# A change to a kernel

A Trainium2 kernel in raw Bass. Each change is traced through the code before it is run; then its result is given, and at the end why.

## The inputs

From the reference program:

~~~python
D_MODEL = 1024
BATCH = 1
SEQ = 256
DEPTH = 2
HEAD_DIM = 64
N_Q_HEADS = 8
N_KV_HEADS = 2
GQA_GROUP = N_Q_HEADS // N_KV_HEADS
ATTN_WIDTH = N_Q_HEADS * HEAD_DIM
KV_WIDTH = N_KV_HEADS * HEAD_DIM
WINDOW = 128
BLOCK = 128
CONV_WIDTH = D_MODEL - ATTN_WIDTH
CONV_KERNEL = 31
IN_PROJ_WIDTH = ATTN_WIDTH + 2 * KV_WIDTH + 2 * CONV_WIDTH
D_FF_DENSE = 2816
N_EXPERTS = 8
TOP_K = 2
D_FF_EXPERT = 3584
N_DENSE = (DEPTH + 1) // 2
N_MOE = DEPTH // 2
NORM_EPS = 1e-6
kernel_name = "hybrid_swa_sink_conformer_moe"
_drawn_inputs = setup_inputs
def setup_inputs(seed: int = 0) -> dict:
    key = jax.random.key(seed)
    ks = jax.random.split(key, 24)
    f32 = jnp.float32
    nrm = lambda k, shape, scale: jax.random.normal(k, shape, f32) * scale
    return {
        "x": nrm(ks[0], (BATCH, SEQ, D_MODEL), 1.0),
        "attn_norm_g": 1.0 + nrm(ks[1], (DEPTH, D_MODEL), 0.02),
        "w_in": nrm(ks[2], (DEPTH, D_MODEL, IN_PROJ_WIDTH), D_MODEL ** -0.5),
        "q_norm_g": 1.0 + nrm(ks[3], (DEPTH, HEAD_DIM), 0.02),
        "k_norm_g": 1.0 + nrm(ks[4], (DEPTH, HEAD_DIM), 0.02),
        "sinks": nrm(ks[5], (DEPTH, N_Q_HEADS), 0.5),
        "conv_w": nrm(ks[6], (DEPTH, CONV_KERNEL, CONV_WIDTH), CONV_KERNEL ** -0.5),
        "conv_b": nrm(ks[7], (DEPTH, CONV_WIDTH), 0.02),
        "conv_ln_g": 1.0 + nrm(ks[8], (DEPTH, CONV_WIDTH), 0.02),
        "conv_ln_b": nrm(ks[9], (DEPTH, CONV_WIDTH), 0.02),
        "w_out": nrm(ks[10], (DEPTH, D_MODEL, D_MODEL), D_MODEL ** -0.5),
        "ffn_norm_g": 1.0 + nrm(ks[11], (DEPTH, D_MODEL), 0.02),
        "dense_w_gate": nrm(ks[12], (N_DENSE, D_MODEL, D_FF_DENSE), D_MODEL ** -0.5),
        "dense_w_up": nrm(ks[13], (N_DENSE, D_MODEL, D_FF_DENSE), D_MODEL ** -0.5),
        "dense_w_down": nrm(ks[14], (N_DENSE, D_FF_DENSE, D_MODEL), D_FF_DENSE ** -0.5),
        "w_router": nrm(ks[15], (N_MOE, D_MODEL, N_EXPERTS), D_MODEL ** -0.5),
        "moe_w_gate": nrm(ks[16], (N_MOE, N_EXPERTS, D_MODEL, D_FF_EXPERT), D_MODEL ** -0.5),
        "moe_w_up": nrm(ks[17], (N_MOE, N_EXPERTS, D_MODEL, D_FF_EXPERT), D_MODEL ** -0.5),
        "moe_w_down": nrm(ks[18], (N_MOE, N_EXPERTS, D_FF_EXPERT, D_MODEL), D_FF_EXPERT ** -0.5),
    }
def setup_inputs(seed=0):
    import zlib
    import numpy as np
    out = dict(_drawn_inputs(seed))
    spreads = {}
    factors = {'q_norm_g': 3.058, 'k_norm_g': 5.324, 'sinks': 2.879}
    for name, (base, spread) in spreads.items():
        noise = np.random.default_rng([zlib.crc32(name.encode()), seed]).standard_normal(out[name].shape)
        drawn = base * np.exp(spread * noise) if base else spread * noise
        out[name] = __import__('jax').numpy.asarray(drawn.astype(out[name].dtype))
    for name, factor in factors.items():
        out[name] = (out[name] * factor).astype(out[name].dtype)
    return out
~~~

## The kernel

This version passes the check below. Parts that the changes do not touch are left out, as marked.

~~~python
from contextlib import ExitStack
import concourse.bass as bass
from concourse import mybir
F32 = mybir.dt.float32
F32R = mybir.dt.float32r
I32 = mybir.dt.int32
ALU = mybir.AluOpType
ACT = mybir.ActivationFunctionType
AX = mybir.AxisListType
P = 128
WINDOW = 128
RAW_RING = 6
# ... lines 13 to 15 left out
def hybrid_trunk(nc, x, attn_norm_g, w_in, q_norm_g, k_norm_g, sinks, conv_w, conv_b, conv_ln_g,
                 conv_ln_b, w_out, ffn_norm_g, dense_w_gate, dense_w_up, dense_w_down,
                 w_router, moe_w_gate, moe_w_up, moe_w_down, out):
    _, S, D = x.shape
    L, _, IN_W = w_in.shape
    HD = q_norm_g.shape[1]
    NH = sinks.shape[1]
    TAPS, CW = conv_w.shape[1], conv_w.shape[2]
    AW = NH * HD
    KVW = (IN_W - AW - 2 * CW) // 2
# ... lines 26 to 28 left out
    NB = S // P
    KC = D // P
# ... lines 31 to 38 stand in the diff
    EG = EFF // 512
    S_FRONT = [0, FRONT_SLOTS + 3 * DG]
    S_DENSE = FRONT_SLOTS
    S_MOE = S_FRONT[1] + FRONT_SLOTS
# ... lines 43 to 47 left out
    with ExitStack() as ctx:
        def sb(name, shape, dt=F32):
            return ctx.enter_context(nc.sbuf_tensor(name, shape, dt))
        def sem(name):
            return ctx.enter_context(nc.semaphore(name))
        raw = sb("raw", [P, RAW_RING, SLOT])
# ... lines 54 to 76 stand in the diff
        ss = sb("ss", [P, 4, NB])
# ... lines 78 to 84 left out
        wr = sb("wr", [P, KC, NE])
# ... lines 86 to 109 left out
        ps = ctx.enter_context(nc.psum_tensor("ps", [P, 8, 512], F32))
# ... lines 111 to 118 stand in the diff
        q_n = h_flat[:, 0:NB * AW].rearrange("p (b n) -> p b n", b=NB)
        q_sq = h_flat[:, D:D + NB * AW].rearrange("p (b n) -> p b n", b=NB)
        ln_sq = sig
        ln_sd = h_flat[:, D:D + S]
        ln_r = h_flat[:, D + S:D + 2 * S]
        k_sq = work_a[:, 0:NB * KVW].rearrange("p (b n) -> p b n", b=NB)
# ... lines 125 to 133 stand in the diff
        onehot = work_b[:, 0:NB * NE * P].rearrange("p (b e c) -> p b e c", b=NB, e=NE)
        hT_plain = work_a[:, 0:KC * S].rearrange("p (k t) -> p k t", k=KC)
# ... lines 136 to 148 stand in the diff
        w_high_done = sem("w_high_done")
        w_low_done = sem("w_low_done")
        w_used = sem("w_used")
        pool_consts = sem("pool_consts")
        dve_consts = sem("dve_consts")
        prm_turned = sem("prm_turned")
        prm_ready = sem("prm_ready")
# ... lines 156 to 158 left out
        h_done = sem("h_done")
        h_turned = sem("h_turned")
        hT_high_done = sem("hT_high_done")
# ... lines 162 to 170 stand in the diff
        qk_rms_done = sem("qk_rms_done")
        qk_step = sem("qk_step")
        qk_turned = sem("qk_turned")
        qkT_done = sem("qkT_done")
        scored = sem("scored")
        biased = sem("biased")
# ... lines 177 to 184 left out
        cat_high_done = sem("cat_high_done")
        cat_low_done = sem("cat_low_done")
        ln_sum = sem("ln_sum")
        ln_step = sem("ln_step")
        ln_sq_done = sem("ln_sq_done")
        ln_sd_done = sem("ln_sd_done")
        silu_c = sem("silu_c")
        x_added = sem("x_added")
# ... lines 193 to 213 left out
        zeros_stored = sem("zeros_stored")
# ... lines 215 to 218 left out
        w_in_v = w_in.rearrange("l (k p) n -> l p k n", p=P)
# ... lines 220 to 223 left out
        eg_v = moe_w_gate.rearrange("o e (k p) f -> (o e) p k f", p=P)
        eu_v = moe_w_up.rearrange("o e (k p) f -> (o e) p k f", p=P)
# ... lines 226 to 228 left out
        VAL, GATE = AW + 2 * KVW, AW + 2 * KVW + CW
# ... lines 230 to 240 left out
        def head_place(h):
            return h % 2 * (NH // 2) + h // 2
# ... lines 243 to 248 left out
        def _(sp):
            def load(s, src, k, i=None, per=0):
                if s >= RAW_RING:
                    sp.wait_ge(w_low_done, at(i, per, s - RAW_RING + 1))
                if i is not None:
                    sp.sem_inc(slot_claimed, 1)
# ... lines 255 to 275 stand in the diff
                for j in range(2):
                    load(s + j, ed_v[e, :, 4 * g + 2 * j:4 * g + 2 * j + 2, :], 2, i, per)
            def expert_steps(s, experts, following, i, per):
                groups = [(e, g) for e in experts for g in range(EG)]
                for n, (e, g) in enumerate(groups):
                    after = groups[n + 1] if n + 1 < len(groups) else following
                    if after is not None:
                        gate_up(s + 6 * n, *after, i, per)
                    down(s + 6 * n + (4 if after is not None else 0), e, g, i, per)
# ... lines 285 to 304 stand in the diff
                    dense_down(S_DENSE + 4 + 3 * u, i * 4 + 2 * u, i)
            dense_down(S_DENSE + 3 * DG - 1, 2 * (DG - 1))
# ... lines 307 to 313 stand in the diff
            with sp.Fori(0, NE // 2 - 1) as i:
                expert_steps(S_MOE + 4, (i * 2, i * 2 + 1), (i * 2 + 2, 0), i, PAIR)
            expert_steps(S_MOE + 4 + (NE // 2 - 1) * PAIR, (NE - 2, NE - 1), None, None, 0)
            overflow_passes(sp, passes_in_all(sp), one_pass)
            for t in range(NB):
                sp.wait_ge(combined, 2 * t + 2)
                sp.dma_start(out_v[:, t, :], xr[:, t, :]).then_inc(out_stored, 16)
            sp.wait_ge(out_stored, 16 * NB)
        @block.gpsimd
        def _(pool):
# ... lines 324 to 343 left out
                               pattern=[[-1, 2 * P]], channel_multiplier=1).then_inc(pool_consts, 1)
# ... lines 345 to 358 stand in the diff
            pool.memset(cacc[:, :, :], 0.0).then_inc(pool_consts, 1)
            pool.wait_ge(pool_consts, 13)
            for m in range(MAX_OVER):
                pool.dma_start(y_dram[(NE + m) * P:(NE + m + 1) * P, :], cacc[:, :, :].rearrange("p c t -> p (c t)")).then_inc(zeros_stored, 16)
            pool.wait_ge(zeros_stored, 16 * MAX_OVER)
# ... lines 364 to 382 left out
        def _(act):
            def high(s, i=None, per=0):
                act.wait_ge(landed[s % RAW_RING], at(i, per // RAW_RING * 16, 16 * (s // RAW_RING + 1)))
                if s >= PART_RING:
                    act.wait_ge(w_used, at(i, per, s - PART_RING + 1))
                act.activation(w_part[0][:, s % PART_RING, :], raw[:, s % RAW_RING, :], ACT.Copy).then_inc(w_high_done, 1)
            def norm(q, slots, split=True):
                for b in range(NB):
# ... lines 391 to 394 left out
                    act.activation(h_td[:, b, :], xr[:, b, :], ACT.Square, accum_out=ss[:, q, b:b + 1]).then_inc(sq_done, 1)
                    act.wait_ge(sq_done, 2 * q + b + 1)
                    act.activation(rms[:, q, b:b + 1], ss[:, q, b:b + 1], ACT.Sqrt, scale=1.0 / D, bias=eps_t[:, :]).then_inc(rms_done, 1)
                for j in range(KC // 2):
# ... lines 399 to 401 left out
                    src = ps[:, j, :].rearrange("p (k t) -> p k t", k=2)
                    if split:
# ... lines 404 to 422 stand in the diff
                    norm(0, (0, 1))
                    high(2)
# ... lines 425 to 491 stand in the diff
                load_table(ACT.Sqrt)
            def gather_high(i, per, e):
                for j in range(2):
                    act.wait_ge(gathered, at(i, 2 * per, 2 * e + j + 1))
                    act.activation(xg[0][:, 4 * j:4 * j + 4, e % 2, :], ps[:, (3, 6)[j], :].rearrange("p (k c) -> p k c", k=4), ACT.Copy).then_inc(xg_high_done, 1)
# ... lines 497 to 571 left out
        def _(dve):
# ... lines 573 to 577 left out
            def low(s, i=None, per=0):
                dve.wait_ge(w_high_done, at(i, per, s + 1))
                r, q = s % RAW_RING, s % PART_RING
                dve.tensor_tensor(w_part[1][:, q, :], raw[:, r, :], w_part[0][:, q, :], ALU.subtract).then_inc(w_low_done, 1)
            def norm(q, slots, split=True):
                if q > 0:
                    for b in range(NB):
                        if b == 0:
# ... lines 586 to 592 stand in the diff
                    dve.wait_ge(gain_loaded[q % 2], 16 * (q // 2 + 1))
                    dve.scalar_tensor_tensor(out=h_td[:, b, :], in0=xr[:, b, :], scalar=rstd[:, q, b:b + 1],
                                             in1=gnorm[:, q % 2, :], op0=ALU.mult, op1=ALU.mult).then_inc(h_done, 1)
                if split:
                    for j in range(KC // 2):
# ... lines 598 to 600 left out
                        dve.tensor_tensor(hT[1][:, 2 * j:2 * j + 2, :], ps[:, j, :].rearrange("p (k t) -> p k t", k=2),
                                          hT[0][:, 2 * j:2 * j + 2, :], ALU.subtract).then_inc(hT_low_done, 1)
# ... lines 603 to 630 stand in the diff
                dve.tensor_scalar(mx[:, t, :], mx[:, t, :], -1.0, None, ALU.mult).then_inc(max_done, 1)
            def normalise(l, t):
# ... lines 633 to 635 left out
                dve.tensor_tensor(scores[t][:, :, 0:n], scores[t][:, :, 0:n],
                                  pinv[:, t, :].unsqueeze(2).to_broadcast([P, NH, n]), ALU.mult).then_inc(probs_done, 1)
            def front(l):
                b = S_FRONT[l]
                if l == 0:
                    norm(0, (0, 1))
# ... lines 642 to 665 stand in the diff
                link(dve.reciprocal(qkr[:, :], qkr[:, :]))
                kr = qkr[:, NB * NH:].rearrange("p (b g) -> p b g", b=NB).unsqueeze(3).to_broadcast([P, NB, NKV, HD])
                k_ps = ps[:, 2, :].rearrange("p (b m d) -> p b m d", b=NB, d=HD)[:, :, 0:NKV, :]
                for r in range(2):
                    dve.tensor_tensor(kdup[:, :, :, r, :], k_ps, kr, ALU.mult).then_inc(qk_ready, 1)
# ... lines 671 to 694 stand in the diff
                low(b + 10)
                for c in range(0, CC, 2):
                    dve.wait_ge(cat_high_done, 4 * l + 3 + c // 2)
                    dve.tensor_tensor(cat[1][:, CC + c:CC + c + 2, :], cacc[:, c:c + 2, :], cat[0][:, CC + c:CC + c + 2, :], ALU.subtract).then_inc(cat_low_done, 1)
# ... lines 699 to 751 left out
            def expert_steps(s, n, e, experts, following, i, pers):
                per_s, per_n, per_e = pers
                for k in range(experts * EG):
# ... lines 755 to 767 left out
                    dve.wait_ge(w_used, at(i, per_s, t + 4))
                    dve.wait_ge(silu_done, at(i, per_n, DG + n + k + 2))
                    dve.tensor_tensor(prod_t, ps[:, 1, :], silu_t, ALU.mult).then_inc(prod_done, 1)
                    low(t + 6, i, per_s)
                    low(t + 7, i, per_s)
            dve.memset(eps_t[:, :], EPS).then_inc(dve_consts, 1)
# ... lines 774 to 780 stand in the diff
            norm(1, (b + 1, b + 2))
            low(b + 3)
            dve.wait_ge(w_used, b + 2)
            dve.wait_ge(silu_done, 1)
            dve.tensor_tensor(prod_t, ps[:, 1, :], silu_t, ALU.mult).then_inc(prod_done, 1)
            dve.wait_ge(act_high_done, 1)
            dve.tensor_tensor(act_part[1][:, 0, :], prod_t, act_part[0][:, 0, :], ALU.subtract).then_inc(act_low_done, 1)
# ... lines 788 to 842 left out
        def _(pe):
            def mm(out_, lhsT, rhs, start, stop=False):
                return pe.matmul(out_, lhsT, rhs, start=start, stop=stop, skip_group_check=True)
            def terms(out_, tokens, tidx, weights, widx, start, stop, weights_move=True):
                for n, (a, w) in enumerate(TERMS):
                    x_ = tokens[a][tidx]
                    w_ = weights[w][widx]
                    lhsT, rhs = (x_, w_) if weights_move else (w_, x_)
                    last = mm(out_, lhsT, rhs, start and n == 0, stop and n == 2)
                return last
            def slot(s, k, i=None, per=0):
                pe.wait_ge(w_low_done, at(i, per, s + 1))
                return [part_slot(0, s, k), part_slot(1, s, k)]
            def order(last_slot):
                return [(0, 0), (0, 1), (1, 0), (1, 1)] if last_slot else [(0, 0), (1, 0), (0, 1), (1, 1)]
            def norm_turn(q):
                for b in range(NB):
                    pe.wait_ge(h_done, 2 * q + b + 1)
                    for k in range(KC):
                        last = pe.transpose(ps[:, k // 2, (k % 2) * S + b * P:(k % 2) * S + (b + 1) * P],
                                            h_td[:, b, k * P:(k + 1) * P], ident[:, :])
                        if b == 1 and k % 2:
                            last.then_inc(h_turned, 1)
# ... lines 866 to 959 stand in the diff
                project(2)
# ... lines 961 to 987 left out
            def gate_up(s, r, i, per):
                for m in range(2):
                    for j in range(2):
                        w = slot(s + 2 * m + j, 4, i, per)
                        for k in range(4):
                            last = terms(ps[:, m, :], xg, (slice(None), 4 * j + k, r, slice(None)), w, (slice(None), k, slice(None)),
                                         j == 0 and k == 0, j == 1 and k == 3)
                        last.then_inc(w_used, 1)
# ... lines 996 to 1096 left out
~~~

## The check

Each version is built for the chip and then run in the instruction-level simulator with its race detector on. The run must end, and the outputs must be finite and agree with the reference within bounds. A version can fail by a data race, a semaphore race, a deadlock, NaN or inf, wrong values, a read of memory that it has not written, or a refusal by the build. The simulator fills memory that was never written with NaN and refuses most reads of bytes that still belong to an earlier tile.

## Change 1, to the kernel above

~~~diff
--- before.py
+++ after.py
@@ -31,8 +31,13 @@
     CC = CW // P
     HP = NH // 2
     PAD = TAPS - 1
+    QUAD = 32
+    TG = (TAPS + 3) // 4
+    CG = CW // QUAD
+    REP = S + 4 * (TG - 1)
+    OUT_BANK = (0, 6)
+    T1_BANK = (0, 1, 6, 7)
     EPS = 1e-6
-    NPRM = TAPS + 3
     assert NB == 2 and KC == 8 and CC == 4 and HD == 64 and NKV == 2 and NH == 8 and L == 2
     FRONT_SLOTS = 11
     DG = DFF // 256
@@ -54,23 +59,25 @@
         w_part = [sb("w_high", [P, PART_RING, SLOT], F32R), sb("w_low", [P, PART_RING, SLOT], F32R)]
         xr = sb("xr", [P, NB, D])
         h_td = sb("h_td", [P, NB, D])
-        hT = [sb("hT_high", [P, KC, S], F32R), sb("hT_low", [P, KC, S], F32R)]
+        hT_both = sb("hT_both", [P, CG * REP], F32R)
         cat = [sb("cat_high", [P, KC, S], F32R), sb("cat_low", [P, KC, S], F32R)]
         act_part = [sb("act_high", [P, 2, 512], F32R), sb("act_low", [P, 2, 512], F32R)]
         gnorm = sb("gnorm", [P, 2, D])
-        hpad = sb("hpad", [P, CC, PAD + S])
+        hpad = sb("hpad", [P, CC, PAD + S + 2])
         cacc = sb("cacc", [P, CC, S])
         v_sb = sb("v_sb", [P, NB, KVW])
         sc0 = sb("sc0", [P, NH, P + 1])
         work_a = sb("work_a", [P, 3072])
         work_b = sb("work_b", [P, NH * (2 * P + 1)])
-        warm = sb("warm", [P, 2])
+        warm = sb("warm", [P, 16])
         ndist = sb("ndist", [P, 2 * P])
         ident = sb("ident", [P, P])
         ones = sb("ones", [P, P])
         mean_w = sb("mean_w", [P, P])
         tri = sb("tri", [P, P])
-        pcol = sb("pcol", [P, L, CC, NPRM])
+        pcol = sb("pcol", [P, 3, L, CC])
+        taps = sb("taps", [P, L, TG, CC, 4])
+        mask = sb("mask", [P, QUAD])
         qkg = sb("qkg", [P, 2, L])
         sink_b = sb("sink_b", [P, L, NH])
         eps_t = sb("eps_t", [P, 1])
@@ -111,8 +118,8 @@
         MAX_OVER = (2 * S) // (P + 1)
         y_dram = nc.dram_tensor("y_slots", ((NE + MAX_OVER) * P, D), F32, kind="Internal").ap()
         zero_r = sb("zero_r", [P, P], F32R)
-        CONST_LOADS = 16 * 11
-        DVE_CONSTS = 5
+        CONST_LOADS = 16 * (3 + 4)
+        DVE_CONSTS = 7
         GATHER_AT = 3
         h_flat = h_td[:, :, :].rearrange("p b d -> p (b d)")
         sig = h_flat[:, 0:CC * S].rearrange("p (c t) -> p c t", c=CC)
@@ -125,9 +132,12 @@
         kdup = work_a[:, 512:1024].rearrange("p (b g r d) -> p b g r d", b=NB, g=NKV, r=2)
         kT = work_a[:, 1024:1536].rearrange("p (g t) -> p g t", g=NKV)
         qT = work_a[:, 2048:3072].rearrange("p (j t) -> p j t", j=HP)
-        prm = work_b[0:NPRM, 0:L * CW].rearrange("n (l c) -> n l c", l=L)
-        head_rows = work_b[0:2 * L, L * CW:L * CW + 2 * HD]
-        HEAD_COLS = L * CC * NPRM
+        hT = [hT_both[:, n * KC * S:(n + 1) * KC * S].rearrange("p (k t) -> p k t", k=KC) for n in range(2)]
+        hrep = hT_both[:, :].bitcast(F32).rearrange("p (c g s) -> p c g s", c=CC, g=4)
+        tap_rows = work_b[:, 0:L * P].rearrange("n (l m) -> n l m", l=L)
+        VEC = 3 * L * CC
+        vec_rows = work_b[0:VEC + 2 * L, L * P:(L + 1) * P]
+        wconv = gnorm[:, :, :].rearrange("p h (i g m) -> p h i g m", i=TG, g=4)
         pT = work_a[:, :].rearrange("p (m h q) -> p m h q", m=3, h=NH)
         sc1 = work_b[:, :].rearrange("p (h s) -> p h s", h=NH)
         scores = [sc0[:, :, :], sc1]
@@ -136,13 +146,14 @@
         y_sb = work_a[:, 0:D]
         silu_t = work_a[:, 2048:2560]
         prod_t = work_a[:, 2560:3072]
-        xg = [t[:, :, :].rearrange("p k (r c) -> p k r c", r=2) for t in hT]
+        xg = [t.rearrange("p k (r c) -> p k r c", r=2) for t in hT]
         y_rows = raw[:, 0:4, 0:D]
-        products = [gnorm[:, m // 2, m % 2 * 2 * S:(m % 2 + 1) * 2 * S].rearrange("p (c t) -> p c t", c=2) for m in range(4)]
         x_loaded = [sem("x_loaded0"), sem("x_loaded1")]
         block0_projected = sem("block0_projected")
         ident_ready = sem("ident_ready")
         consts_loaded = sem("consts_loaded")
+        taps_loaded = sem("taps_loaded")
+        sinks_loaded = sem("sinks_loaded")
         gain_loaded = [sem("gain_loaded0"), sem("gain_loaded1")]
         landed = [sem(f"landed{i}") for i in range(RAW_RING)]
         slot_claimed = sem("slot_claimed")
@@ -162,9 +173,10 @@
         hT_low_done = sem("hT_low_done")
         sig_done = sem("sig_done")
         glu_done = sem("glu_done")
-        conv_dve = sem("conv_dve")
-        conv_pool = sem("conv_pool")
-        product_done = sem("product_done")
+        replicated = sem("replicated")
+        wconv_built = sem("wconv_built")
+        conv_done = sem("conv_done")
+        conv_copied = sem("conv_copied")
         qk_sq_done = sem("qk_sq_done")
         v_done = sem("v_done")
         qk_ss_done = sem("qk_ss_done")
@@ -255,21 +267,29 @@
                 sp.dma_start(raw_slot(s, k), src).then_inc(landed[s % RAW_RING], 16)
             def front(l):
                 b = S_FRONT[l]
-                for n, col in enumerate((VAL, GATE, 0)):
+                for j in range(2):
+                    load(b + j, w_in_v[l, :, 4 * j:4 * j + 4, 0:512], 4)
+                if l == 0:
+                    constants()
+                load(b + 2, w_in_v[l, :, :, AW:AW + 2 * KVW], 8)
+                for n, col in enumerate((VAL, GATE)):
                     for j in range(2):
-                        load(b + 2 * n + j, w_in_v[l, :, 4 * j:4 * j + 4, col:col + 512], 4)
-                    if l == 0 and n == 0:
-                        constants()
-                load(b + 6, w_in_v[l, :, :, AW:AW + 2 * KVW], 8)
+                        load(b + 3 + 2 * n + j, w_in_v[l, :, 4 * j:4 * j + 4, col:col + 512], 4)
                 for j in range(4):
                     load(b + 7 + j, w_out_v[l, :, 2 * j:2 * j + 2, :], 2)
+            def replicate(l):
+                sp.wait_ge(glu_done, l + 1)
+                for j in range(4):
+                    for g in range(4):
+                        sp.dma_start(hrep[QUAD * j:QUAD * (j + 1), :, g, :], hpad[QUAD * g:QUAD * (g + 1), :, j:j + REP]).then_inc(replicated, 16)
             def dense_gate_up(s, col, i=None):
                 load(s, dg_v[:, :, bass.ds(col, 256)], 8, i, 6)
                 load(s + 1, du_v[:, :, bass.ds(col, 256)], 8, i, 6)
             def dense_down(s, row, i=None):
                 load(s, dd_v[:, bass.ds(row, 2), :], 2, i, 6)
-            def gate_up(s, e, g, i, per):
-                for n, v in enumerate((eg_v, eu_v)):
+            def gate_up(s, e, g, i, per, half=(0, 1)):
+                for n in half:
+                    v = (eg_v, eu_v)[n]
                     for j in range(2):
                         load(s + 2 * n + j, v[e, :, 4 * j:4 * j + 4, 512 * g:512 * g + 512], 4, i, per)
             def down(s, e, g, i, per):
@@ -285,20 +305,20 @@
             def bcast(ap):
                 return ap.partition_broadcast(P)
             def constants():
-                sp.dma_start(prm[0:TAPS, :, :], conv_w.rearrange("l k c -> k l c")).then_inc(consts_loaded, 16)
                 for r, v in enumerate((conv_b, conv_ln_g, conv_ln_b)):
-                    sp.dma_start(prm[TAPS + r:TAPS + r + 1, :, :], v.rearrange("(o l) c -> o l c", o=1)).then_inc(consts_loaded, 16)
+                    sp.dma_start(vec_rows[L * CC * r:L * CC * (r + 1), :], v.rearrange("l (c p) -> (l c) p", p=P)).then_inc(consts_loaded, 16)
                 for r in range(2):
                     for n, g in enumerate((q_norm_g, k_norm_g)):
-                        sp.dma_start(head_rows[n * L:(n + 1) * L, r * HD:(r + 1) * HD], g).then_inc(consts_loaded, 16)
+                        sp.dma_start(vec_rows[VEC + n * L:VEC + (n + 1) * L, r * HD:(r + 1) * HD], g).then_inc(consts_loaded, 16)
                 for l in range(L):
-                    sp.dma_start(sink_b[:, l, :], bcast(sinks[l])).then_inc(consts_loaded, 16)
-                sp.dma_start(wr[:, :, :], w_router.rearrange("o (k p) e -> p (o k) e", p=P)).then_inc(consts_loaded, 16)
+                    sp.dma_start(sink_b[:, l, :], bcast(sinks[l])).then_inc(sinks_loaded, 16)
+                sp.dma_start(wr[:, :, :], w_router.rearrange("o (k p) e -> p (o k) e", p=P)).then_inc(sinks_loaded, 16)
             sp.dma_start(xr[:, 0, :], x_v[:, 0, :]).then_inc(x_loaded[0], 16)
             sp.dma_start(gnorm[:, 0, :], bcast(attn_norm_g[0])).then_inc(gain_loaded[0], 16)
             sp.dma_start(xr[:, 1, :], x_v[:, 1, :]).then_inc(x_loaded[1], 16)
             front(0)
             dense_gate_up(S_DENSE, 0)
+            replicate(0)
             with sp.Fori(0, (DG - 1) // 2) as i:
                 for u in range(2):
                     dense_gate_up(S_DENSE + 2 + 3 * u, i * 512 + 256 * (u + 1), i)
@@ -307,7 +327,9 @@
             sp.wait_ge(h_done, 4)
             sp.dma_start(gnorm[:, 0, :], bcast(attn_norm_g[1])).then_inc(gain_loaded[0], 16)
             front(1)
-            gate_up(S_MOE, 0, 0, None, 0)
+            gate_up(S_MOE, 0, 0, None, 0, (0,))
+            replicate(1)
+            gate_up(S_MOE, 0, 0, None, 0, (1,))
             def one_pass(e, m):
                 gate_up(S_OVER, e, 0, m, OVER)
                 expert_steps(S_OVER + 4, (e,), None, m, OVER)
@@ -345,14 +367,21 @@
             pool.wait_ge(pool_consts, 11)
             pool.affine_select(out=ndist[:, :], in_=ndist[:, :], compare_op=ALU.is_ge, fill=-1e30, base=WINDOW - 1 - P,
                                pattern=[[1, 2 * P]], channel_multiplier=-1).then_inc(pool_consts, 1)
+            pool.wait_ge(dve_consts, DVE_CONSTS)
+            for l in range(L):
+                for i in range(TG):
+                    n = min(4, TAPS - 4 * i)
+                    pool.dma_start(tap_rows[CG * i:CG * (i + 1), l, 0:QUAD * n].rearrange("g (j c) -> g j c", j=n),
+                                   conv_w[l, 4 * i:4 * i + n, :].rearrange("j (g c) -> g j c", c=QUAD)).then_inc(taps_loaded, 16)
             def conv(l):
-                for tap in range(1, TAPS):
-                    n = TAPS * l + tap
-                    pool.wait_ge(product_done, 2 * (n + 1))
-                    if tap > 1:
-                        pool.wait_ge(conv_pool, n - 1 - l)
-                    pool.tensor_tensor(cacc[:, 2:4, :], cacc[:, 2:4, :], products[tap % 4], ALU.add).then_inc(conv_pool, 1)
-                pool.wait_ge(conv_pool, (TAPS - 1) * (l + 1))
+                pool.wait_ge(h_done, 4 * l + 2)
+                pool.wait_ge(prm_ready, 4)
+                for c in range(CC):
+                    if c > 1:
+                        pool.wait_ge(conv_done, CC * l + c - 1)
+                    pool.tensor_tensor(wconv[:, c % 2], mask[:, :].unsqueeze(1).unsqueeze(1).to_broadcast([P, TG, 4, QUAD]),
+                                       taps[:, l, :, c, :].unsqueeze(3).to_broadcast([P, TG, 4, QUAD]), ALU.mult).then_inc(wconv_built, 1)
+                pool.wait_ge(conv_done, CC * (l + 1))
                 pool.dma_start(gnorm[:, 1, :], ffn_norm_g[l].partition_broadcast(P)).then_inc(gain_loaded[1], 16)
             conv(0)
             pool.wait_ge(cat_low_done, 4)
@@ -404,19 +433,13 @@
                         act.activation(hT[0][:, 2 * j:2 * j + 2, :], src, ACT.Copy).then_inc(hT_high_done, 1)
                     else:
                         act.activation(hT_plain[:, 2 * j:2 * j + 2, :], src, ACT.Copy).then_inc(hT_plain_done, 1)
-            def multiply(l, first, end):
-                for tap in range(first, end):
-                    if tap > 4:
-                        act.wait_ge(conv_pool, (TAPS - 1) * l + tap - 4)
-                    for c in range(2, CC):
-                        w = pcol[:, l, c, tap:tap + 1]
-                        src = hpad[:, c, tap:tap + S]
-                        if tap == 0:
-                            act.activation(cacc[:, c, :], src, ACT.Identity, scale=w, bias=pcol[:, l, c, TAPS:TAPS + 1]).then_inc(product_done, 1)
-                        else:
-                            act.activation(products[tap % 4][:, c - 2, :], src, ACT.Copy, scale=w).then_inc(product_done, 1)
+            def conv_copy(l, c):
+                act.wait_ge(conv_done, CC * l + c + 1)
+                act.activation(cacc[:, c, :], ps[:, 4 + c // 2, c % 2 * S:(c % 2 + 1) * S], ACT.Identity, bias=pcol[:, 0, l, c:c + 1]).then_inc(conv_copied, 1)
+            tables = [0]
             def load_table(function):
-                act.activation(warm[:, 0:1], eps_t[:, :], function)
+                tables[0] += 1
+                act.activation(warm[:, tables[0] - 1:tables[0]], eps_t[:, :], function)
             def front(l):
                 b = S_FRONT[l]
                 if l == 0:
@@ -425,67 +448,62 @@
                 else:
                     norm(2, (b + 2,))
                 high(b + 3)
+                act.wait_ge(w_used, b + 2)
+                act.activation(q_sq, ps[:, 0:2, :], ACT.Square).then_inc(qk_sq_done, 1)
                 high(b + 4)
-                high(b + 5)
-                act.wait_ge(w_used, b + 4)
-                act.activation(sig, ps[:, 6:8, :].rearrange("p a (c t) -> p (a c) t", c=2), ACT.Sigmoid).then_inc(sig_done, 1)
-                high(b + 6)
-                act.wait_ge(glu_done, l + 1)
-                if l == 0:
-                    act.wait_ge(prm_ready, 3)
-                else:
-                    act.wait_ge(zeros_stored, 16 * MAX_OVER)
-                multiply(l, 0, 5)
-                high(b + 7)
-                act.wait_ge(w_used, b + 6)
-                act.activation(q_sq, ps[:, 0:2, :], ACT.Square).then_inc(qk_sq_done, 1)
-                multiply(l, 5, 8)
-                load_table(ACT.Sqrt)
-                act.wait_ge(w_used, b + 7)
+                act.wait_ge(w_used, b + 3)
                 kv = ps[:, 2, :].rearrange("p (b n) -> p b n", b=NB)
                 act.activation(k_sq, kv[:, :, 0:KVW], ACT.Square).then_inc(qk_sq_done, 1)
+                act.activation(v_sb[:, :, :], kv[:, :, KVW:2 * KVW], ACT.Copy).then_inc(v_done, 1)
                 act.wait_ge(qk_ss_done, 2 * l + 2)
                 act.activation(qkr[:, :], qkss[:, :], ACT.Sqrt, scale=1.0 / HD, bias=eps_t[:, :]).then_inc(qk_rms_done, 1)
-                multiply(l, 8, 10)
-                multiply(l, 10, 11)
+                high(b + 5)
+                high(b + 6)
+                load_table(ACT.Sigmoid)
                 act.wait_ge(qk_turned, 2 * l + 1)
                 act.activation(kT[:, :, :], ps[:, 3, :].rearrange("p (g t) -> p g t", g=NKV), ACT.Copy, scale=qkg[:, 1, l:l + 1]).then_inc(qkT_done, 1)
-                act.activation(v_sb[:, :, :], kv[:, :, KVW:2 * KVW], ACT.Copy).then_inc(v_done, 1)
-                multiply(l, 11, 12)
                 act.wait_ge(qk_turned, 2 * l + 2)
-                act.activation(qT[:, :, :], ps[:, 4:6, :].rearrange("p a (j t) -> p (a j) t", j=2), ACT.Copy, scale=qkg[:, 0, l:l + 1]).then_inc(qkT_done, 1)
-                multiply(l, 12, 16)
+                act.activation(qT[:, :, :], ps[:, 0:2, :].rearrange("p a (j t) -> p (a j) t", j=2), ACT.Copy, scale=qkg[:, 0, l:l + 1]).then_inc(qkT_done, 1)
+                high(b + 7)
+                act.wait_ge(w_used, b + 7)
+                act.activation(sig, ps[:, 6:8, :].rearrange("p a (c t) -> p (a c) t", c=2), ACT.Sigmoid).then_inc(sig_done, 1)
+                load_table(ACT.Exp)
                 high(b + 8)
-                multiply(l, 16, 21)
-                load_table(ACT.Exp)
                 for t in range(NB):
-                    if t:
-                        multiply(l, 21, 26)
                     act.wait_ge(max_done, NB * l + t + 1)
                     for h in range(NH):
                         act.activation(scores[t][:, h, :], scores[t][:, h, :], ACT.Exp, bias=mx[:, t, h:h + 1],
                                        accum_out=psums[:, t, h:h + 1]).then_inc(exp_done, 1)
-                for m in range(3):
+                def turn_copied(m):
                     act.wait_ge(p_turned, 3 * l + m + 1)
-                    bank = (4, 0, 2)[m]
+                    bank = (2, 0, 6)[m]
                     act.activation(pT[:, m, :, :], ps[:, bank:bank + 2, :].rearrange("p a (h q) -> p (a h) q", h=4), ACT.Copy).then_inc(pT_done, 1)
-                    if m == 0:
-                        multiply(l, 26, TAPS)
-                for t in range(NB):
+                def attended(t):
                     act.wait_ge(pv_done, NB * l + t + 1)
-                    act.activation(cat[0][:, 0:HP, t * P:(t + 1) * P], ps[:, 6 + t, :].rearrange("p (j q) -> p j q", j=HP), ACT.Copy).then_inc(cat_high_done, 1)
+                    act.activation(cat[0][:, 0:HP, t * P:(t + 1) * P], ps[:, 2 + t, :].rearrange("p (j q) -> p j q", j=HP), ACT.Copy).then_inc(cat_high_done, 1)
+                if l:
+                    act.wait_ge(zeros_stored, 16 * MAX_OVER)
+                conv_copy(l, 0)
+                conv_copy(l, 1)
+                turn_copied(0)
+                conv_copy(l, 2)
                 high(b + 9)
+                attended(0)
+                conv_copy(l, 3)
+                turn_copied(1)
+                turn_copied(2)
+                attended(1)
                 load_table(ACT.Sqrt)
                 act.wait_ge(ln_step, 2 * l + 1)
                 act.activation(ln_sq, cacc[:, :, :], ACT.Square).then_inc(ln_sq_done, 1)
                 act.wait_ge(ln_sum, 2 * l + 2)
-                act.activation(ln_sd, ps[:, 1, 0:S], ACT.Sqrt, bias=eps_t[:, :]).then_inc(ln_sd_done, 1)
+                act.activation(ln_sd, ps[:, 5, 0:S], ACT.Sqrt, bias=eps_t[:, :]).then_inc(ln_sd_done, 1)
                 high(b + 10)
                 load_table(ACT.Silu)
                 act.wait_ge(ln_step, 2 * l + 2)
                 for c in range(CC):
-                    act.activation(cacc[:, c, :], cacc[:, c, :], ACT.Silu, scale=pcol[:, l, c, TAPS + 1:TAPS + 2],
-                                   bias=pcol[:, l, c, TAPS + 2:TAPS + 3]).then_inc(silu_c, 1)
+                    act.activation(cacc[:, c, :], cacc[:, c, :], ACT.Silu, scale=pcol[:, 1, l, c:c + 1],
+                                   bias=pcol[:, 2, l, c:c + 1]).then_inc(silu_c, 1)
                     if c % 2:
                         act.wait_ge(silu_c, CC * l + c + 1)
                         act.activation(cat[0][:, CC + c - 1:CC + c + 1, :], cacc[:, c - 1:c + 1, :], ACT.Copy).then_inc(cat_high_done, 1)
@@ -586,7 +604,8 @@
                             dve.wait_ge(block0_projected, q)
                         else:
                             dve.wait_ge(w_used, (S_DENSE, S_FRONT[1], S_MOE)[q - 1])
-                        dve.tensor_tensor(xr[:, b, :], xr[:, b, :], ps[:, 4 + 2 * b:6 + 2 * b, :].rearrange("p a n -> p (a n)"), ALU.add).then_inc(x_added, 1)
+                        bank = OUT_BANK[b] if q % 2 else 4 + 2 * b
+                        dve.tensor_tensor(xr[:, b, :], xr[:, b, :], ps[:, bank:bank + 2, :].rearrange("p a n -> p (a n)"), ALU.add).then_inc(x_added, 1)
                 for b in range(NB):
                     dve.wait_ge(rms_done, 2 * q + b + 1)
                     link(dve.reciprocal(rstd[:, q, b:b + 1], rms[:, q, b:b + 1]))
@@ -603,28 +622,16 @@
                 if q > 0:
                     for slot in slots:
                         low(slot)
-            def conv(l, first, end):
-                for tap in range(first, end):
-                    for c in range(2):
-                        n = 2 * (TAPS * l + tap) + c
-                        w = pcol[:, l, c, tap:tap + 1]
-                        src = hpad[:, c, tap:tap + S]
-                        if tap == 0:
-                            dve.tensor_scalar(cacc[:, c, :], src, w, pcol[:, l, c, TAPS:TAPS + 1],
-                                              ALU.mult, ALU.add).then_inc(conv_dve, 1)
-                        else:
-                            dve.wait_ge(conv_dve, n - 1)
-                            dve.scalar_tensor_tensor(out=cacc[:, c, :], in0=src, scalar=w, in1=cacc[:, c, :],
-                                                     op0=ALU.mult, op1=ALU.add).then_inc(conv_dve, 1)
             def bias_and_max(l, t):
                 n = P * (t + 1)
                 dve.wait_ge(pool_consts, 12)
                 dve.wait_ge(scored, NB * l + t + 1)
-                banks = ps[:, 0:4, :] if t else ps[:, 6:8, :]
-                raw_s = banks.rearrange("p a (h s) -> p (a h) s", s=n)
+                per_bank = 512 // n
                 for h in range(NH):
+                    m = head_place(h)
+                    raw_s = ps[:, T1_BANK[m // per_bank] if t else 2 + m // per_bank, m % per_bank * n:(m % per_bank + 1) * n]
                     dve.scalar_tensor_tensor(out=scores[t][:, h, 0:n], in0=ndist[:, 2 * P - n:2 * P], scalar=2.0 ** (-8.0 * (h + 1) / NH),
-                                             in1=raw_s[:, head_place(h), :], op0=ALU.mult, op1=ALU.add).then_inc(biased, 1)
+                                             in1=raw_s, op0=ALU.mult, op1=ALU.add).then_inc(biased, 1)
                 dve.tensor_copy(scores[t][:, :, n], sink_b[:, l, :]).then_inc(biased, 1)
                 dve.wait_ge(biased, (NH + 1) * (NB * l + t + 1))
                 link(dve.tensor_reduce(mx[:, t, :], scores[t], AX.X, ALU.max))
@@ -642,24 +649,10 @@
                     low(2)
                 else:
                     norm(2, (b + 2,))
-                for j in range(3, 6):
-                    low(b + j)
-                dve.wait_ge(sig_done, l + 1)
-                dve.tensor_tensor(hpad[:, :, PAD:PAD + S], ps[:, 4:6, :].rearrange("p a (c t) -> p (a c) t", c=2), sig, ALU.mult).then_inc(glu_done, 1)
-                dve.wait_ge(glu_done, l + 1)
-                low(b + 6)
-                if l == 0:
-                    dve.wait_ge(prm_turned, 1)
-                    dve.tensor_copy(pcol[:, :, :, :].rearrange("p l c n -> p (l c n)"), ps[:, 3, 0:HEAD_COLS]).then_inc(prm_ready, 1)
-                    dve.tensor_scalar(qkg[:, 0, :], ps[:, 3, HEAD_COLS:HEAD_COLS + L], HD ** -0.5, None, ALU.mult).then_inc(prm_ready, 1)
-                    dve.tensor_copy(qkg[:, 1, :], ps[:, 3, HEAD_COLS + L:HEAD_COLS + 2 * L]).then_inc(prm_ready, 1)
-                    dve.wait_ge(prm_ready, 3)
-                else:
-                    dve.wait_ge(zeros_stored, 16 * MAX_OVER)
-                conv(l, 0, 5)
+                low(b + 3)
                 dve.wait_ge(qk_sq_done, 2 * l + 1)
                 dve.tensor_reduce(qkss[:, 0:NB * NH], q_sq.rearrange("p b (h d) -> p (b h) d", d=HD), AX.X, ALU.add).then_inc(qk_ss_done, 1)
-                conv(l, 5, 7)
+                low(b + 4)
                 dve.wait_ge(qk_sq_done, 2 * l + 2)
                 dve.tensor_reduce(qkss[:, NB * NH:], k_sq.rearrange("p b (h d) -> p (b h) d", d=HD), AX.X, ALU.add).then_inc(qk_ss_done, 1)
                 dve.wait_ge(qk_rms_done, l + 1)
@@ -671,24 +664,31 @@
                 q3 = q_n.rearrange("p b (h d) -> p (b h) d", d=HD)
                 dve.tensor_tensor(q3, ps[:, 0:2, :].rearrange("p b (h d) -> p (b h) d", d=HD),
                                   qkr[:, 0:NB * NH].unsqueeze(2).to_broadcast([P, NB * NH, HD]), ALU.mult).then_inc(qk_ready, 1)
-                conv(l, 7, 13)
+                if l == 0:
+                    dve.wait_ge(prm_turned, 1)
+                    dve.tensor_copy(taps[:, :, :, :, :].rearrange("p l i c g -> p (l i c g)"), ps[:, 3, 0:L * P]).then_inc(prm_ready, 1)
+                    dve.tensor_copy(pcol[:, :, :, :].rearrange("p v l c -> p (v l c)"), ps[:, 3, L * P:L * P + VEC]).then_inc(prm_ready, 1)
+                    dve.tensor_scalar(qkg[:, 0, :], ps[:, 3, L * P + VEC:L * P + VEC + L], HD ** -0.5, None, ALU.mult).then_inc(prm_ready, 1)
+                    dve.tensor_copy(qkg[:, 1, :], ps[:, 3, L * P + VEC + L:L * P + VEC + 2 * L]).then_inc(prm_ready, 1)
+                low(b + 5)
+                low(b + 6)
                 low(b + 7)
-                conv(l, 13, 16)
+                dve.wait_ge(sig_done, l + 1)
+                dve.tensor_tensor(hpad[:, :, PAD:PAD + S], ps[:, 4:6, :].rearrange("p a (c t) -> p (a c) t", c=2), sig, ALU.mult).then_inc(glu_done, 1)
+                if l == 0:
+                    dve.wait_ge(sinks_loaded, 16 * 3)
                 bias_and_max(l, 0)
-                conv(l, 16, 20)
+                bias_and_max(l, 1)
                 normalise(l, 0)
-                bias_and_max(l, 1)
-                conv(l, 20, 24)
+                low(b + 8)
                 normalise(l, 1)
-                conv(l, 24, TAPS)
+                low(b + 9)
                 for t in range(NB):
                     dve.wait_ge(cat_high_done, 4 * l + t + 1)
-                    dve.tensor_tensor(cat[1][:, 0:HP, t * P:(t + 1) * P], ps[:, 6 + t, :].rearrange("p (j q) -> p j q", j=HP),
+                    dve.tensor_tensor(cat[1][:, 0:HP, t * P:(t + 1) * P], ps[:, 2 + t, :].rearrange("p (j q) -> p j q", j=HP),
                                       cat[0][:, 0:HP, t * P:(t + 1) * P], ALU.subtract).then_inc(cat_low_done, 1)
-                low(b + 8)
                 dve.wait_ge(ln_sum, 2 * l + 1)
-                dve.tensor_tensor(cacc[:, :, :], cacc[:, :, :], ps[:, 0, 0:S].unsqueeze(1).to_broadcast([P, CC, S]), ALU.subtract).then_inc(ln_step, 1)
-                low(b + 9)
+                dve.tensor_tensor(cacc[:, :, :], cacc[:, :, :], ps[:, 4, 0:S].unsqueeze(1).to_broadcast([P, CC, S]), ALU.subtract).then_inc(ln_step, 1)
                 dve.wait_ge(ln_sd_done, l + 1)
                 link(dve.reciprocal(ln_r, ln_sd))
                 dve.tensor_tensor(cacc[:, :, :], cacc[:, :, :], ln_r.unsqueeze(1).to_broadcast([P, CC, S]), ALU.mult).then_inc(ln_step, 1)
@@ -774,7 +774,11 @@
             dve.memset(ones[:, :], 1.0).then_inc(dve_consts, 1)
             dve.memset(mean_w[:, :], 1.0 / CW).then_inc(dve_consts, 1)
             dve.memset(hpad[:, :, 0:PAD], 0.0).then_inc(dve_consts, 1)
+            dve.memset(hpad[:, :, PAD + S:], 0.0).then_inc(dve_consts, 1)
+            dve.memset(tap_rows[3 * QUAD:4 * QUAD, :, 3 * QUAD:4 * QUAD], 0.0).then_inc(dve_consts, 1)
             dve.memset(zero_r[:, :].bitcast(F32), 0.0).then_inc(dve_consts, 1)
+            dve.wait_ge(ident_ready, 2)
+            dve.tensor_reduce(mask[:, :], ident[:, :].rearrange("p (j c) -> p c j", c=QUAD), AX.X, ALU.add).then_inc(prm_ready, 1)
             front(0)
             b = S_DENSE
             low(b)
@@ -866,94 +870,111 @@
             def front(l):
                 b = S_FRONT[l]
                 norm_turn(2 * l)
-                for m in range(2):
+                for j in range(2):
+                    w = slot(b + j, 4)
+                    pe.wait_ge(hT_low_done, 8 * l + 2 * j + 2)
+                    for k in range(4):
+                        for t in range(NB):
+                            last = terms(ps[:, t, :], hT, (slice(None), 4 * j + k, slice(t * P, (t + 1) * P)), w, (slice(None), k, slice(None)),
+                                         j == 0 and k == 0, j == 1 and k == 3)
+                    last.then_inc(w_used, 1)
+                w = slot(b + 2, 8)
+                for k in range(8):
+                    for t in range(NB):
+                        last = terms(ps[:, 2, t * 2 * KVW:(t + 1) * 2 * KVW], hT, (slice(None), k, slice(t * P, (t + 1) * P)), w, (slice(None), k, slice(None)),
+                                     k == 0 and t == 0, k == 7)
+                last.then_inc(w_used, 1)
+                if l == 0:
+                    pe.wait_ge(consts_loaded, CONST_LOADS)
+                    pe.wait_ge(taps_loaded, 16 * L * TG)
+                    for m in range(L):
+                        pe.transpose(ps[:, 3, m * P:(m + 1) * P], tap_rows[:, m, :], ident[:, :])
+                    pe.transpose(ps[:, 3, L * P:L * P + VEC + 2 * L], vec_rows, ident[0:VEC + 2 * L, 0:VEC + 2 * L]).then_inc(prm_turned, 1)
+                def channels(m):
                     for j in range(2):
-                        w = slot(b + 2 * m + j, 4)
-                        if m == 0:
-                            pe.wait_ge(hT_low_done, 8 * l + 2 * j + 2)
+                        w = slot(b + 3 + 2 * m + j, 4)
                         for c in range(CC):
                             o = ps[:, 4 + 2 * m + c // 2, (c % 2) * S:(c % 2 + 1) * S]
                             for k in range(4):
                                 last = terms(o, hT, (slice(None), 4 * j + k, slice(None)), w, (slice(None), k, slice(c * P, (c + 1) * P)),
                                              j == 0 and k == 0 and c % 2 == 0, j == 1 and k == 3, weights_move=False)
                         last.then_inc(w_used, 1)
+                channels(0)
                 if l == 0:
-                    pe.wait_ge(consts_loaded, CONST_LOADS)
-                    for m in range(L):
-                        for c in range(CC):
-                            o = (m * CC + c) * NPRM
-                            pe.transpose(ps[:, 3, o:o + NPRM], prm[:, m, c * P:(c + 1) * P], ident[0:NPRM, 0:NPRM])
-                    pe.transpose(ps[:, 3, HEAD_COLS:HEAD_COLS + 2 * L], head_rows, ident[0:2 * L, 0:2 * L]).then_inc(prm_turned, 1)
-                for j in range(2):
-                    w = slot(b + 4 + j, 4)
-                    for k in range(4):
-                        for t in range(NB):
-                            last = terms(ps[:, t, :], hT, (slice(None), 4 * j + k, slice(t * P, (t + 1) * P)), w, (slice(None), k, slice(None)),
-                                         j == 0 and k == 0, j == 1 and k == 3)
-                    last.then_inc(w_used, 1)
-                w = slot(b + 6, 8)
-                for k in range(8):
-                    for t in range(NB):
-                        last = terms(ps[:, 2, t * 2 * KVW:(t + 1) * 2 * KVW], hT, (slice(None), k, slice(t * P, (t + 1) * P)), w, (slice(None), k, slice(None)),
-                                     k == 0 and t == 0, k == 7)
-                last.then_inc(w_used, 1)
-                if l == 0:
-                    pe.wait_ge(prm_ready, 3)
+                    pe.wait_ge(prm_ready, 5)
                 pe.wait_ge(qk_ready, 3 * l + 2)
                 for t in range(NB):
                     for g in range(NKV):
                         last = pe.transpose(ps[:, 3, g * S + t * P:g * S + (t + 1) * P], kdup[:, t, g].rearrange("p r d -> p (r d)"), ident[:, :])
                 last.then_inc(qk_turned, 1)
                 pe.wait_ge(qk_ready, 3 * l + 3)
-                pe.wait_ge(glu_done, l + 1)
                 for t in range(NB):
                     for j in range(HP):
-                        last = pe.transpose(ps[:, 4 + j // 2, (j % 2) * S + t * P:(j % 2) * S + (t + 1) * P], q_n[:, t, j * P:(j + 1) * P], ident[:, :])
+                        last = pe.transpose(ps[:, j // 2, (j % 2) * S + t * P:(j % 2) * S + (t + 1) * P], q_n[:, t, j * P:(j + 1) * P], ident[:, :])
                 last.then_inc(qk_turned, 1)
+                channels(1)
                 pe.wait_ge(qkT_done, 2 * l + 2)
                 pe.wait_ge(v_done, l + 1)
                 for t in range(NB):
                     n = P * (t + 1)
                     per_bank = 512 // n
+                    if t:
+                        pe.wait_ge(sig_done, l + 1)
                     for h in range(NH):
                         r, m = h % 2, head_place(h)
-                        o = ps[:, (0 if t else 6) + m // per_bank, (m % per_bank) * n:(m % per_bank + 1) * n]
+                        o = ps[:, T1_BANK[m // per_bank] if t else 2 + m // per_bank, (m % per_bank) * n:(m % per_bank + 1) * n]
                         last = mm(o, qT[r * HD:(r + 1) * HD, h // 2, t * P:(t + 1) * P], kT[r * HD:(r + 1) * HD, h // (NH // NKV), 0:n], True, True)
                     last.then_inc(scored, 1)
-                for m, (t, kb, bank) in enumerate(((0, 0, 4), (1, 0, 0), (1, 1, 2))):
+                def conv_chunk(c):
+                    pe.wait_ge(wconv_built, CC * l + c + 1)
+                    for i in range(TG):
+                        for g in range(4):
+                            last = mm(ps[QUAD * g:QUAD * (g + 1), 4 + c // 2, c % 2 * S:(c % 2 + 1) * S], wconv[:, c % 2, i, g, :],
+                                      hrep[:, c, g, 4 * i:4 * i + S], i == 0, i == TG - 1)
+                    last.then_inc(conv_done, 1)
+                def turn_probs(m):
+                    t, kb, bank = ((0, 0, 2), (1, 0, 0), (1, 1, 6))[m]
                     pe.wait_ge(probs_done, NB * l + t + 1)
                     for h in range(NH):
                         last = pe.transpose(ps[:, bank + h // 4, (h % 4) * P:(h % 4 + 1) * P], scores[t][:, h, kb * P:(kb + 1) * P], ident[:, :])
                     last.then_inc(p_turned, 1)
-                    if m == 1:
-                        continue
+                def attend(t):
                     pe.wait_ge(pT_done, 3 * l + (1, 3)[t])
                     for g in range(NKV):
                         for r in range(2):
                             h0 = g * (NH // NKV) + r
-                            o = ps[r * HD:(r + 1) * HD, 6 + t, 2 * g * P:(2 * g + 2) * P]
+                            o = ps[r * HD:(r + 1) * HD, 2 + t, 2 * g * P:(2 * g + 2) * P]
                             for kb in range(t + 1):
                                 last = mm(o, v_sb[:, kb, g * HD:(g + 1) * HD], pT[:, t + kb, h0:h0 + 3:2, :], kb == 0, kb == t)
                     last.then_inc(pv_done, 1)
+                pe.wait_ge(replicated, 16 * 16 * (l + 1))
+                conv_chunk(0)
+                conv_chunk(1)
+                turn_probs(0)
+                conv_chunk(2)
+                attend(0)
+                conv_chunk(3)
+                turn_probs(1)
+                turn_probs(2)
                 def project(j):
                     w = slot(b + 7 + j, 2)
                     for t, k in order(j == 3):
                         for hf in range(2):
-                            last = terms(ps[:, 4 + 2 * t + hf, :], cat, (slice(None), 2 * j + k, slice(t * P, (t + 1) * P)), w, (slice(None), k, slice(hf * 512, (hf + 1) * 512)),
+                            last = terms(ps[:, OUT_BANK[t] + hf, :], cat, (slice(None), 2 * j + k, slice(t * P, (t + 1) * P)), w, (slice(None), k, slice(hf * 512, (hf + 1) * 512)),
                                          j == 0 and k == 0, j == 3 and k == 1)
                         if j == 3 and (t, k) == (0, 1):
                             last.then_inc(block0_projected, 1)
                     last.then_inc(w_used, 1)
-                pe.wait_ge(conv_dve, 2 * TAPS * (l + 1))
-                pe.wait_ge(conv_pool, (TAPS - 1) * (l + 1))
+                pe.wait_ge(conv_copied, CC * (l + 1))
                 for c in range(CC):
-                    last = mm(ps[:, 0, 0:S], mean_w[:, :], cacc[:, c, :], c == 0, c == CC - 1)
+                    last = mm(ps[:, 4, 0:S], mean_w[:, :], cacc[:, c, :], c == 0, c == CC - 1)
                 last.then_inc(ln_sum, 1)
+                attend(1)
                 pe.wait_ge(cat_low_done, 4 * l + 2)
                 project(0)
                 pe.wait_ge(ln_sq_done, l + 1)
                 for c in range(CC):
-                    last = mm(ps[:, 1, 0:S], mean_w[:, :], ln_sq[:, c, :], c == 0, c == CC - 1)
+                    last = mm(ps[:, 5, 0:S], mean_w[:, :], ln_sq[:, c, :], c == 0, c == CC - 1)
                 last.then_inc(ln_sum, 1)
                 project(1)
                 pe.wait_ge(cat_low_done, 4 * l + 3)
~~~

### Trace

1. Hunks in order.
- Constants: `QUAD=32`, `TG=(31+3)//4=8`, `CG=16`, `REP=256+28=284`, `OUT_BANK=(0,6)`, `T1_BANK=(0,1,6,7)`.
- Buffers: `hT_both` [P,4544] F32R, `hpad` width 288, `pcol` [P,3,L,CC], new `taps`, `mask`, `warm` 16 wide.
- `CONST_LOADS=112`, `DVE_CONSTS=7`.
- Views: `hT`, `hrep` over `hT_both`; `tap_rows`, `vec_rows` over `work_b`; `wconv` over `gnorm`.
- New semaphores: `taps_loaded`, `sinks_loaded`, `replicated`, `wconv_built`, `conv_done`, `conv_copied`.
- SP: slots reordered to Q, KV, VAL, GATE; `replicate`; `constants` rewritten.
- Pool: tap DMAs, builds `wconv`.
- ACT, DVE, PE `front`: convolution moves to matmuls, PSUM banks renumbered, `prm_ready` gains the `mask` increment.

2. Counts. `constants` makes 3 + 4 DMAs on `consts_loaded` = 112, and 3 on `sinks_loaded` = 48; both match their waits. The printed memsets on `dve_consts` number 7: eps, ones, mean_w, two `hpad`, `tap_rows`, `zero_r`. Taps: 16 DMAs = 256 = `16 * L * TG`. `replicated`: 256 per layer, waited in full.

3. Written bytes. `tap_rows` rows are 16i+g, columns 32j+c. For i=7, n=3, so rows 112..127, columns 96..127 get no DMA. The memset covers rows 96..127, columns 96..127. Rows 96..111 are then overwritten by the i=6 DMA, issued after `pool.wait_ge(dve_consts, DVE_CONSTS)`. `vec_rows` has 28 rows: 0..23 vectors, 24..27 gains in two 64-column halves. `hrep` reads `hpad` up to column 3+284=287, inside 288, and columns 286..287 are memset. `hrep` splits 4544 as 4·4·284, and matmul i=7 reads columns 28..283. No unwritten read turns up.

4. Values. After the transpose, partition (j,c) and column (i, group) hold tap 4i+j of channel 32·group+c, matching `taps` as (l i c g). `mask[p,c]` is 1 where p%32=c. Output partition 32g+m sums tap(4i+j)·`hpad[ch, j+4i+t]`, the same offset as the old `tap:tap + S`. Tap 31 is zero. In `conv_chunk`, `i == 0` starts each g in its own quadrant. Chunk 1 starts in bank 4 after chunk 0 has finished, so only bits are cleared and chunk 0's data stays.

5. `prm_ready`. Increments, all on DVE: `mask` gives 1, the `taps` copy 2, `pcol` 3, `qkg[:, 0, :]` 4, `qkg[:, 1, :]` 5. Pool waits for 4, which covers `mask` and `taps`. PE waits `pe.wait_ge(prm_ready, 5)` before overwriting bank 3 with K transposes, and ACT reads `qkg` only after `qk_turned`. Deadlock? DVE waits `prm_turned` after `qk_ready`. PE raises `prm_turned` after slot 2 and before its `prm_ready` wait, and `channels(0)` needs `low(3)`, `low(4)`, which DVE issues earlier. There is no cycle here.

6. Bank 3 against `channels(0)`: DVE reads bank 3 while PE writes banks 4 and 5, a different pair. Banks 2 and 3 take the t=0 scores after `qkT_done` and `v_done`; `k_ps` was read before `qk_ready`. Both are ordered.

7. `h_td` aliasing. `sig` and `q_n` both occupy `h_flat[:, 0:1024]`. ACT writes `sig` after `act.wait_ge(qk_turned, 2 * l + 2)`, which follows the transposes reading `q_n`. Closed by that wait.

8. SP ring. `replicate(0)` comes after the loads of slots 11 and 12, which wait for `w_low_done` 6 and 7. DVE issues `low(5)`, `low(6)` before the GLU multiply, so they do not depend on `replicated`. DVE `low(7)` needs `high(7)`, which waits `w_used` at 7−PART_RING+1. `PART_RING` is defined in lines left out. For layer 1, only two MoE slots precede `replicate(1)`; they wait on b+5 and b+6, the same pattern. `replicate` overwrites `hT` after `glu_done`, which follows `sig_done`, which follows `w_used` b+7, the last `hT` read.

9. Banks 4 and 5 against the GLU read. `conv_chunk` writes there after `replicated`, which follows `glu_done`. Ordered.

10. Bank 4 within the convolution, layer 0. PE issues `conv_chunk(0)` and `conv_chunk(1)` back to back. Chunk 0 writes `ps[.., 4, 0:256]` and raises `conv_done` to 1. Chunk 1 writes `ps[.., 4, 256:512]` in all four quadrants, 32 fp32 matmuls, waiting only on `pe.wait_ge(wconv_built, CC * l + c + 1)` = 2. Pool builds c=0 and c=1 with no `conv_done` wait, since that wait sits under `if c > 1`. ACT runs `conv_copy(l, 0)`: `act.wait_ge(conv_done, CC * l + c + 1)` = 1, then it reads `ps[:, 4, 0:256]` on all 128 partitions. Does anything order that read with chunk 1's writes? The read waits for chunk 0 only. Before it, ACT waits `max_done` (from `scored`, earlier than the convolution), and for l=1 `zeros_stored`, a Pool chain from layer 0. PE waits on `conv_copied` only at `CC * (l + 1)`, after all chunks. So the ACT read of bank 4 and the PE writes of chunk 1 to bank 4 are unordered in both directions. The Trainium skill, page "PSUM — Partial Sum Buffer", states that two engines on one bank and quadrant collide even at disjoint columns, and that guarding must be by bank rather than by address. This is a PSUM bank conflict.

11. Bank 5 repeats the shape. `conv_copy(l, 2)` waits `conv_done` 3 and reads `ps[:, 5, 0:256]`. PE issues `attend(0)` and then `conv_chunk(3)`, writing `ps[.., 5, 256:512]`. `attend(0)` waits `pT_done` 1 from `turn_copied(0)`, which ACT issues before `conv_copy(l, 2)`, so it says nothing about that read. Chunk 3 waits `wconv_built` 4, which follows `conv_done` 2 only. A second unordered pair on one bank.

12. Remaining banks. `turn_probs(0)` into 2,3 follows `probs_done` 1; DVE has by then passed the `biased` wait for both t. `attend(0)` writes bank 2 after `pT_done` 1. `attended(0)` on ACT reads bank 2 and DVE reads it after `cat_high_done`. `turn_probs(1)` and `(2)` reuse 0,1,6,7 after `probs_done` 2. `attend(1)` into bank 3 follows `pT_done` 3. `project` into 0,1,6,7 follows `cat_low_done`, later than those copies. The mean in bank 4 follows `conv_copied`.

13. `gnorm` as `wconv`: halves c%2 are rewritten after `conv_done` c−1, and the FFN gain DMA waits for `conv_done` 4. The first write waits `h_done` 4l+2, past the reads of half 0 in this norm and of half 1 in the previous one. `cacc` in layer 1 is written after `zeros_stored`. The output partition starts 0, 32, 64, 96 are legal column tiles.

14. Weighing. Counts, layouts and values hold, and no wait cycle shows in the printed lines. The missing order between `conv_copy(l, 0)` and `conv_chunk(1)` on bank 4 exists on every schedule of layer 0, and bank 5 follows it. Less certain is whether the detector flags disjoint columns of one bank; the check lists bank conflicts among data races. The forecast is failure by a PSUM bank conflict on bank 4.

Verdict before the run: it fails with a data race (chance of passing: 22 in 100).

### Result

The version failed with a data race.

~~~text
PsumBankConflict: PSUM bank conflict (core 0): Activation READ(ps) and the earlier PE WRITE(ps) both use PSUM bank 4, partitions 0-31, and nothing orders them: the earlier instruction is PE instruction #376 and engine Activation is only synchronized with PE instructions through #367.
Prior Instruction I-4976 :  PE Matmult out=[dt.float32@ps_set+2304:[[4096, 32], [1, 256]]] in=[dt.float32@hT_both_set+1144:[[4544, 128], [1, 256]], dt.float32@gnorm_set+1280:[[2048, 128], [1, 32]]] start_tensor_calc=False stop_tensor_calc=False tile_size=(128, 32) tile_position=(0, 0) 
Current Instruction I-1655 : ACT Activation wait:S[conv_done]>=1 out=[dt.float32@cacc_set:[[1024, 128], [1, 256]]] in=[dt.float32@ps_set+2048:[[4096, 128], [1, 256]], dt.float32@pcol_set:[[24, 128], [1, 1]], 1, 0] func=ActivationFunctionType.Identity  update:S[conv_copied]++1
~~~

## Trying a fix

Steps 10 and 11 found it. PE #376 is chunk 1's matmul i=2, g=0: `ps` 2304 = 4·512+256, `hT_both` 1144 = 4·284+8, `gnorm` 1280 = 1024+256. Activation reads from 2048, synchronized only through #367. Each copy must wait for its bank's second chunk.

~~~diff
--- before.py
+++ after.py
@@ -435,5 +435,5 @@
                         act.activation(hT_plain[:, 2 * j:2 * j + 2, :], src, ACT.Copy).then_inc(hT_plain_done, 1)
             def conv_copy(l, c):
-                act.wait_ge(conv_done, CC * l + c + 1)
+                act.wait_ge(conv_done, CC * l + c // 2 * 2 + 2)
                 act.activation(cacc[:, c, :], ps[:, 4 + c // 2, c % 2 * S:(c % 2 + 1) * S], ACT.Identity, bias=pcol[:, 0, l, c:c + 1]).then_inc(conv_copied, 1)
             tables = [0]
~~~

Copies 0 and 1 now wait for `conv_done` 4l+2, copies 2 and 3 for 4l+4, so each bank is read only after both of its chunks. The risk is deadlock: chunk 3 follows `attend(0)`, which needs `turn_copied(0)`, issued before `conv_copy(l, 2)`; Pool's build waits only for `conv_done`. No cycle shows. The later write to bank 4 already waits for `conv_copied`. A hidden later fault or a left-out wait remains possible. Chance of passing: 85 in 100.

The patched version passed the check.

The run confirms that the one changed wait removes the reported pair and leaves no deadlock; it did not test bank 5 alone, and the patched version was not run on a chip. It cures the fault and gives up overlaps, among them copy 0 with chunk 1, and copy 2 with chunk 3. A wait on `conv_copied` before each odd chunk would also do. "Pool's build waits only for `conv_done`" is false: it first waits for `h_done` and `prm_ready`.

## Why change 1 failed

The deciding rule comes from the Trainium skill, page "PSUM — Partial Sum Buffer", and the message agrees with it: two engines on one bank and quadrant collide even at disjoint columns. On a chip, an overlap raises a collision error and the reader mostly gets wrong data, so the harm is real. Before the change the convolution multiplied and added from `hpad` into `cacc`, with no PSUM bank in between to share.

The trace in hindsight. Step 10 decided it, naming the pair the message reports. One slip in step 3: "reads `hpad` up to column 3+284=287"; the slice `j:j + REP` ends before 287, so the last column read is 286, still memset. The result settles step 14's doubt: the detector does flag disjoint columns of one bank. Step 14 also says that the check lists bank conflicts among data races; the printed check does not name them, and only the result shows one counted so. Step 11's bank 5 pair follows from the code but was not reported; the patched version lacks it, since c=2 waits for 4 in layer 0. Step 8 rested on `PART_RING`, defined in left-out lines; the patched version keeps that SP order and ran to the end in the simulator.

To carry over. When matmul outputs are packed two to a PSUM bank and another engine copies them out one at a time, check that each copy is ordered against every TensorE write to that bank and quadrant, not only those to the columns it reads.
